# A change to a kernel

A Trainium2 kernel in raw Bass. Each change is traced through the code before it is run; then its result is given, and at the end why.

## The inputs

From the reference program:

~~~python
D_MODEL = 1024
BATCH = 1
SEQ = 2048
DEPTH = 2
CHUNK = 64
D_MIX = D_MODEL
HEAD_DIM = 64
ATT_WIDTH = D_MIX // 2
ATT_HEADS = ATT_WIDTH // HEAD_DIM
ATT_KV_HEADS = ATT_HEADS // 4
ATT_GROUP = ATT_HEADS // ATT_KV_HEADS
KV_WIDTH = ATT_KV_HEADS * HEAD_DIM
WINDOW = 128
WINDOW_CHUNKS = WINDOW // CHUNK
POOL_WIDTH = D_MIX // 4
POOL_WINDOWS = (2, 4, 8, 16)
POOL_GROUPS = len(POOL_WINDOWS)
POOL_GROUP_DIM = POOL_WIDTH // POOL_GROUPS
RET_WIDTH = D_MIX // 4
RET_HEADS = RET_WIDTH // HEAD_DIM
ROPE_BASE = 10000.0
IN_SIZES = (ATT_WIDTH, KV_WIDTH, KV_WIDTH, POOL_WIDTH, RET_WIDTH, RET_WIDTH, RET_WIDTH, RET_WIDTH)
D_IN = sum(IN_SIZES)
IN_SPLITS = [int(s) for s in np.cumsum(IN_SIZES)[:-1]]
N_EXPERTS = 32
N_EXPERT_GROUPS = 8
EXPERTS_PER_GROUP = N_EXPERTS // N_EXPERT_GROUPS
TOP_K = 2
D_EXPERT = D_MODEL // 2
EPS = 1e-6
kernel_name = "hybrid_swa_pool_retention_grouped_moe"
_drawn_inputs = setup_inputs
def setup_inputs(seed: int = 0) -> dict:
    key = jax.random.key(seed)
    ks = jax.random.split(key, 16)
    f32 = jnp.float32
    n = lambda k, shape, sc: jax.random.normal(k, shape, f32) * sc
    return {
        "x": n(ks[0], (BATCH, SEQ, D_MODEL), 1.0),
        "norm_mix": 1.0 + n(ks[1], (DEPTH, D_MODEL), 0.1),
        "w_in": n(ks[2], (DEPTH, D_MODEL, D_IN), D_MODEL ** -0.5),
        "q_norm": 1.0 + n(ks[3], (DEPTH, HEAD_DIM), 0.1),
        "k_norm": 1.0 + n(ks[4], (DEPTH, HEAD_DIM), 0.1),
        "sinks": n(ks[5], (DEPTH, ATT_HEADS), 0.5),
        "pool_w": n(ks[6], (DEPTH, POOL_GROUPS, POOL_GROUP_DIM, POOL_GROUP_DIM), POOL_GROUP_DIM ** -0.5),
        "pool_scale": 1.0 + n(ks[7], (DEPTH, POOL_WIDTH), 0.1),
        "w_out": n(ks[8], (DEPTH, D_MIX, D_MODEL), 0.5 * D_MIX ** -0.5),
        "norm_ffn": 1.0 + n(ks[9], (DEPTH, D_MODEL), 0.1),
        "router_w": n(ks[10], (D_MODEL, N_EXPERTS), D_MODEL ** -0.5),
        "router_b": n(ks[11], (N_EXPERTS,), 0.01),
        "w_gate": n(ks[12], (DEPTH, N_EXPERTS, D_MODEL, D_EXPERT), D_MODEL ** -0.5),
        "w_up": n(ks[13], (DEPTH, N_EXPERTS, D_MODEL, D_EXPERT), D_MODEL ** -0.5),
        "w_down": n(ks[14], (DEPTH, N_EXPERTS, D_EXPERT, D_MODEL), 0.5 * D_EXPERT ** -0.5),
    }
def setup_inputs(seed=0):
    import zlib
    import numpy as np
    out = dict(_drawn_inputs(seed))
    spreads = {}
    factors = {'sinks': 6.636}
    for name, (base, spread) in spreads.items():
        noise = np.random.default_rng([zlib.crc32(name.encode()), seed]).standard_normal(out[name].shape)
        drawn = base * np.exp(spread * noise) if base else spread * noise
        out[name] = __import__('jax').numpy.asarray(drawn.astype(out[name].dtype))
    for name, factor in factors.items():
        out[name] = (out[name] * factor).astype(out[name].dtype)
    return out
~~~

## The kernel

This version passes the check below. Parts that the changes do not touch are left out, as marked.

~~~python
from contextlib import ExitStack
import numpy as np
import concourse.bass as bass
from concourse import mybir
P = 128
SEQ, D, DEPTH = 2048, 1024, 2
TILES = SEQ // P
DC = D // P
DIN = 2048
HD = 64
QW, KVW, UW, RW = 512, 128, 256, 256
Q0, K0, V0 = 0, QW, QW + KVW
# ... lines 13 to 113 left out
    both = lambda a: np.concatenate([a, a], 1)[:, :, None]
# ... lines 115 to 127 left out
def program(nc, x, small, w_in, w_out, w_gate, w_up, w_down, consts_d, rot_d, pads_d, out):
# ... lines 129 to 134 left out
    with ExitStack() as ctx:
# ... lines 136 to 139 left out
        bank = [ctx.enter_context(nc.psum_tensor(f"bank{i}", [P, 512], F32)) for i in range(8)]
# ... lines 141 to 146 left out
        ident, before, ones, causal = (const(n) for n in ("ident", "before", "ones", "causal"))
# ... lines 148 to 249 left out
        sums_ready, pe_sumsq, row_norm = sem("sums_ready"), sem("pe_sumsq"), sem("row_norm")
# ... lines 251 to 266 left out
        sumsq_f, hT_ready = sem("sumsq_f"), sem("hT_ready")
# ... lines 268 to 272 left out
        pe_ykv, kvd_read, ysq_ready, z_ready = sem("pe_ykv"), sem("kvd_read"), sem("ysq_ready"), sem("z_ready")
# ... lines 274 to 358 left out
        def _(e):
# ... lines 360 to 362 left out
            for l in range(DEPTH):
# ... lines 364 to 408 left out
                def clear():
                    if l == 0:
                        wait_alone(e, x_adds, 1)
                        for k in range(-2, PADS // P):
                            e.dma_start(hrows[SEQ + k * P:SEQ + (k + 1) * P, :], h2n).then_inc(pad_rows, 16)
                            if k >= 0:
                                e.dma_start(out[SEQ + k * P:SEQ + (k + 1) * P, :], h2n).then_inc(pad_rows, 16)
                    e.dma_start(table.rearrange("(p n) k -> p (n k)", p=P),
                                pads_d.rearrange("(p n) k -> p (n k)", p=P)).then_inc(table_clear, 16)
                def store_made(i):
                    wait_alone(e, made_ready, l * 8 + i + 1)
                    k = (0, 1, 2, 1, 0, 2, 1, 2)[i]
                    e.dma_start(wt[i * P:i * P + P, :], made[k]).then_inc(made_stored[k], 16)
                def load_block(k):
                    j = k % 7
                    if k >= FACTORED_BLOCKS:
                        n, d = (k - FACTORED_BLOCKS) // 2, 4 * ((k - FACTORED_BLOCKS) % 2)
                    else:
                        n, d = 2 * (k // 7 % 2) + (j == 5), 4 * (j in (1, 5))
                    if k < FACTORED_BLOCKS and j in (2, 3, 4, 6):
                        i = k // 7 % 2 * 4 + {4: 0, 3: 1, 2: 2, 6: 3}[j]
                        src = wt[i * P:i * P + P, :]
                    else:
                        src = w_in[bass.ds(l, 1), n, :, d * 512:(d + 4) * 512].rearrange("o p c -> p (o c)")
                    e.dma_start(ring[k % SLOTS].rearrange("p d c -> p (d c)"), src).then_inc(ring_full[k % SLOTS], 16)
                def store_x(s, b):
                    t0 = l * TILES + s
                    wait_alone(e, x_new, t0 * 2)
                    e.dma_start(out[rows(s - 1), :], xr[1 - b]).then_inc(x_stored, 16)
                    if s < TILES - 1:
                        if s > 1:
                            wait_alone(e, h2T_ready, t0 - 1)
                        wait_alone(e, x_stored, t0 * 16)
                        for a in range(4):
                            e.dma_start(hq[32 * a:32 * a + 32, :].rearrange("p (g c) -> p g c", g=4),
                                        out[rows(s - 1), PIECE * a:PIECE * a + PIECE].rearrange("(g s) c -> s g c", g=4)).then_inc(hq_full, 16)
                def step(s, b, front, back, tail):
                    t0 = l * TILES + s
                    if s == TILES:
                        wait_alone(e, slots_written, (t0 - 2) * 32)
                        wait_alone(e, chosen_ready, l + 1)
                        chosen0 = e.value_load(chosen[0:1, 0:1], min_val=0, max_val=NE - 1)
                        e.dma_start(tab[:, 0, 0, :], table[bass.ds(e.snap(chosen0 * STRIDE), P), :]).then_inc(early_in, 16)
                        wait_alone(e, prod_done, (l + 1) * PRODS)
                        load_weights(chosen0, 0)
                        store_x(TILES - 1, 1 - b)
                    if s in FACTORED:
                        wait_alone(e, prod_done, prod_of(l, s, 0))
                        load_block((s - 2) * 7 + SLOTS)
                    if tail:
                        wait_alone(e, h2n_ready, t0 - 1)
                        if s == TILES:
                            wait_alone(e, rows0_in, h0 + 16)
                        e.dma_start(hrows[rows(s - 2), :], h2n if s <= TILES else hq).then_inc(h_stored, 16)
                    if front:
                        if tail:
                            wait_alone(e, rope_ready, t0 - 1)
                        e.dma_start(rt[b].rearrange("p n h d -> p (n h d)"), rot_d[rows(s), :]).then_inc(rt_full[b], 16)
                        if s == 0:
                            load_rest()
                            wait_alone(e, hT_ready, t0 + 2)
                            load_pieces(2)
                            for i in range(4):
                                store_made(i)
                            wait_alone(e, hT_ready, t0 + 3)
# ... lines 474 to 480 stand in the diff
                    if s == 1:
                        for k, n in enumerate((2, 3, 3)):
                            wait_alone(e, made_stored[k], (l + 1) * n * 16)
                        wait_alone(e, prod_done, whole_prod(l, 2, 1))
                        for k in range(SLOTS):
                            load_block(k)
                        wait_alone(e, prod_done, whole_prod(l, 2, 3))
                        load_x(xr[b], xr_full[b], s)
                    if s in FACTORED:
                        for j in range(1, 7):
                            wait_alone(e, prod_done, prod_of(l, s, j))
                            load_block((s - 2) * 7 + j + SLOTS)
                    if s == TILES - 2:
                        for n in range(2):
                            wait_alone(e, prod_done, whole_prod(l, TILES - 1, n))
                            for k in range(2):
                                load_block(FACTORED_BLOCKS + SLOTS + 2 * n + k)
# ... lines 498 to 503 stand in the diff
                    for g in range(2):
                        for k, w in enumerate((w_gate, w_up)):
                            src = w[bass.ds(l, 1), bass.ds(i, 1), :, :].rearrange("o u (p d) f -> p (o u d) f", d=DC)
                            e.dma_start(wexp[:, b, g, k * 2048:(k + 1) * 2048].rearrange("p (d f) -> p d f", d=4),
                                        src[:, 4 * g:4 * g + 4, :]).then_inc(w_full[g][b], 16)
                    if n is not None:
                        wait_alone(e, down_done, n + 1)
                    for k in range(2):
                        src = w_down[bass.ds(l, 1), bass.ds(i, 1), k * 256:(k + 1) * 256, :]
                        e.dma_start(wexp[:, b, 2, k * 2048:(k + 1) * 2048].rearrange("p (f c) -> p f c", f=2),
                                    src.rearrange("o u (f p) c -> p (o u f) c", p=P)).then_inc(w_full[2][b], 16)
                steps(e, step)
                def load_table(i, slot, full):
                    w, g = WIDTHS[i], GROUPS[i]
                    for a in range(4):
                        e.dma_start(tab[32 * a:32 * a + w // g, i, 0:g, :], table[bass.ds(slot, w), :].rearrange(
                            "(g s) c -> s g c", g=g)).then_inc(full, 16)
                    if BY_ROWS[i]:
                        e.dma_start(tab[:, i, GMAX - 1, :], table[bass.ds(slot, P), :]).then_inc(full, 16)
                def load_table0(slot):
                    e.dma_start(tab0[:, :], table[bass.ds(slot, P), :]).then_inc(tab0_in, 16)
                wait_alone(e, order_ready, l + 1)
                second = e.value_load(order[0:1, 1:2], min_val=0, max_val=NE - 1)
                wait_alone(e, slots_written, (l + 1) * TILES * 32)
                wait_alone(e, h_stored, (l + 1) * TILES * 16)
                load_table(1, e.snap(second * STRIDE), tab_full[1])
                load_weights(second, 1, h0 * 2 + 1)
                load_table0(e.snap(e.value_load(chosen[0:1, 0:1], min_val=0, max_val=NE - 1) * STRIDE))
                R = read_rounds(e, l)
                with e.Fori(0, R) as r:
                    h = e.snap(halves)
                    wait_alone(e, x_adds, h * 2 + 1)
                    def expert(i, half, b, w):
                        n = h * 2 + i
                        wait_alone(e, gu_done, n * 2 + 2)
                        if i == 0:
                            with e.If(r > 0):
                                first = e.value_load(order[0:1, 0:1], min_val=0, max_val=NE - 1)
                                load_table0(e.snap(first * STRIDE + r * w))
                                following = e.value_load(order[0:1, 1:2], min_val=0, max_val=NE - 1)
                                load_table(1, e.snap(following * STRIDE + r * WIDTHS[1]), tab_full[1])
                                load_weights(first, b, n)
                            return
                        if i < NE - 1:
                            following = e.value_load(order[0:1, i + 1:i + 2], min_val=0, max_val=NE - 1)
                            load_table(i + 1, e.snap(following * STRIDE + r * WIDTHS[i + 1]), tab_full[(i + 1) % 4])
                        if i == 1:
                            with e.If(r > 0):
                                load_weights(e.value_load(order[0:1, 1:2], min_val=0, max_val=NE - 1), b, n)
                        else:
                            load_weights(e.value_load(order[0:1, i:i + 1], min_val=0, max_val=NE - 1), b, n)
                    experts(expert)
                    e.reg_add(halves, halves, NE // 2)
            wait_alone(e, x_adds, e.snap(halves) * 2 + 1)
            e.wait_ge(x_stored, DEPTH * TILES * 16)
            e.wait_ge(h_stored, DEPTH * TILES * 16)
            e.wait_ge(table_clear, DEPTH * 16)
            e.wait_ge(pad_rows, PAD_STORES * 16)
        @block.gpsimd
        def _(e):
            e.memset(h2n, 0.0)
            for k in range(2):
                e.memset(v0w[k], 0.0)
            e.memset(kTr, 0.0)
            e.drain().then_inc(x_adds, 1)
# ... lines 569 to 584 left out
            for l in range(DEPTH):
                def step(s, b, front, back, tail):
                    t0 = l * TILES + s
                    o = 1 - b
                    if back:
# ... lines 590 to 593 left out
                    if front:
# ... lines 595 to 599 left out
                        if back:
# ... lines 601 to 615 left out
                        if back:
# ... lines 617 to 650 left out
                    if s == TILES:
                        wait_alone(e, early_in, (l + 1) * 16)
                        wait_alone(e, h_stored, (t0 - 2) * 16)
                        wait_alone(e, hT_ready, (l + 1) * TILES)
# ... lines 655 to 729 left out
        def _(e):
# ... lines 731 to 735 left out
            for l in range(DEPTH):
# ... lines 737 to 777 left out
                def step(s, b, front, back, tail):
# ... lines 779 to 809 left out
                    if back:
# ... lines 811 to 826 left out
                    if back:
# ... lines 828 to 864 left out
                    if tail and not back:
# ... lines 866 to 870 left out
                    if tail and not back:
# ... lines 872 to 876 left out
                    if front and s >= LATE:
                        u_in()
                    if back:
# ... lines 880 to 883 left out
                    if front and s < LATE:
                        u_in()
                    if tail and back and s != TILES:
# ... lines 887 to 891 left out
                    if back:
# ... lines 893 to 901 left out
                    if back:
# ... lines 903 to 973 left out
        def _(e):
# ... lines 975 to 1011 left out
            for l in range(DEPTH):
# ... lines 1013 to 1029 left out
                def turn_of(t):
# ... lines 1031 to 1037 left out
                    e.drain().then_inc(hT_ready, 1)
# ... lines 1039 to 1066 left out
                def qk_sums(s):
                    wait_columns(e.wait_ge, l, s, 0)
                    wait_columns(e.wait_ge, l, s, 1)
                    v.tensor_tensor(sq, rows_of(s)[:, 0:640], rows_of(s)[:, 0:640], ALU.mult)
                    e.drain()
                    v.tensor_reduce(stat[:, 52:62], sq.rearrange("p (h d) -> p h d", h=10), X, ALU.add)
                    e.drain()
                    if s >= LATE:
                        return
                    if s < 2:
                        rstd(stat[:, 52:62], (stat[:, 52:62], HD))
                        return
                    e.wait_ge(sumsq_2, l * TILES + s - 1)
                    rstd(stat[:, 52:63], (stat[:, 52:62], HD), (stat[:, 62:63], D))
                    v.tensor_scalar(stat[:, 1:2], stat[:, 62:63], -1.0, None, ALU.mult).then_inc(r2_ready, 1)
                    h2n_of(s - 1, stat[:, 62:63])
# ... lines 1083 to 1113 left out
                    else:
                        e.wait_ge(h_stored, (l * TILES + s - 1) * 16)
                    v.tensor_scalar(h2n, xr[(s - 1) % 2], factor, None, ALU.mult).then_inc(h2n_ready, 1)
                def norm_2(s):
                    e.wait_ge(sumsq_2, l * TILES + s)
                    rstd(stat[:, 5:6], (stat[:, 4:5], D))
                    v.tensor_scalar(stat[:, 1:2], stat[:, 5:6], -1.0, None, ALU.mult).then_inc(r2_ready, 1)
                    if s < TILES:
                        h2n_of(s, stat[:, 5:6])
                def add_blocks(s):
                    ahead = (s + 1) // 2 % 2
                    e.wait_ge(prod_done, whole_prod(l, 2, 3) if s == 1 else prod_of(l, s, 5))
                    first, second = by_d(blocks_12[ahead]), by_d(blocks_22[ahead])
                    v.tensor_tensor(sums_of[0], by_d(block_21), second, ALU.add)
                    v.tensor_tensor(sums_of[2], first[:, 0:4], by_d(block_21), ALU.subtract)
                    e.drain()
                    v.tensor_tensor(sums_of[1], sums_of[0], first[:, 0:4], ALU.subtract)
                    e.drain()
                    v.tensor_tensor(sums_of[3], first[:, 4:8], sums_of[1], ALU.subtract)
                    e.drain().then_inc(sums_ready, 1)
                def add_x(s, o, k):
                    e.wait_ge(pe_oproj, (l * TILES + s - 1) * 2 + k + 1)
                    if k == 0:
                        e.wait_ge(xr_full[o], half_count(l, s - 1, o))
                    cols = slice(512 * k, 512 * k + 512)
                    v.tensor_tensor(xr[o][:, cols], xr[o][:, cols], bIP[k][:, :], ALU.add).then_inc(x_new, 1)
                def step(s, b, front, back, tail):
                    t0 = l * TILES + s
                    o = 1 - b
                    def h2T_in():
                        if s < TILES:
                            e.wait_ge(hq_full, (l * (TILES - 2) + s - 1) * 64)
                            v.transpose(h2T.rearrange("p d (g n) -> p g d n", g=4), hq)
                        else:
                            e.wait_ge(pe_h2T, l * 2 + s - TILES + 1)
                            v.tensor_copy(h2T[:, 0:4], bA[:, :].rearrange("p (d n) -> p d n", d=4))
                        e.drain().then_inc(h2T_ready, 1)
                    if s == 0:
                        if l > 0:
                            v.tensor_copy(first_at[:, 0:1], tab[:, NE - 1, GMAX - 1, 0:1])
                            e.drain()
                            v.tensor_scalar(spots[0], const("entries"), first_at[:, 0:1], None, ALU.is_equal).then_inc(last_spots, 1)
                        e.wait_ge(gmix8_full, (l + 1) * 16)
                        e.wait_ge(pe_x0, l + 1)
                        v.tensor_tensor(by_d(whole_hT(0))[:, 4:8], bD[:, :].rearrange("p (d n) -> p d n", d=4),
                                        bc(gmix8[:, 4:8].unsqueeze(2), [P, 4, P]), ALU.mult)
                        e.drain().then_inc(hT_ready, 1)
                        begin_layer()
                        e.wait_ge(sumsq_f, l * TILES + 1)
                        rstd(stat[:, 0:1], (xss[:, 0:1], D))
                        e.nop().then_inc(row_norm, 1)
                        hT_of(1)
                        qk_sums(0)
                        qk_scaled(0)
                        for i in range(4):
                            make(i)
                        hT_of(2)
                        for i in range(4, 8):
                            make(i)
                        e.wait_ge(made_stored[1], (l + 1) * 48)
                        qkr_turn(0)
                        hT_of(3)
                    if s == 1:
                        for k, n in enumerate((2, 3, 3)):
                            e.wait_ge(made_stored[k], (l + 1) * n * 16)
# ... lines 1179 to 1185 stand in the diff
                    if back:
                        e.wait_ge(pe_scores, t0)
                        for k in range(2):
                            v.tensor_tensor(iT.rearrange("p (j a) n -> p a j n", a=2)[:, k],
                                            (bE, bF)[k][:, 0:256].rearrange("p (j n) -> p j n", j=2),
                                            bc(causal.unsqueeze(1), [P, 2, P]), ALU.mult)
                        e.drain().then_inc(inner_ready, 1)
                        if isinstance(s, int) and s == 1:
                            for k in range(2):
                                v.memset((bC, bD)[k][:, :].rearrange("p (g c n) -> p g c n", g=2, c=2)[:, :, 0, 64:128], -3e38)
                            e.drain()
                        for k in range(2):
                            v.tensor_reduce(stat[:, 8 + 4 * k:12 + 4 * k], (bC, bD)[k][:, :].rearrange("p (g n) -> p g n", g=4),
                                            X, ALU.max)
                        e.drain()
                        v.tensor_tensor(stat[:, 8:16], stat[:, 8:16], sink, ALU.max)
                        e.drain()
# ... lines 1203 to 1208 stand in the diff
                        else:
                            norm_2(TILES)
                            e.wait_ge(pe_numbers, l + 1)
                            spot(0)
                    if s == TILES:
                        add_x(TILES - 1, b, 1)
                    if back:
                        e.wait_ge(tanh_gate, t0)
                        v.scalar_tensor_tensor(out=sg, in0=eg, scalar=1.0, in1=rows_of(s - 1)[:, RG0:RG0 + RW],
                                               op0=ALU.add, op1=ALU.mult).then_inc(silu_ready, 1)
                        e.wait_ge(exp_done, t0)
                        v.tensor_tensor(stat[:, 24:32], stat[:, 24:32], stat[:, 40:48], ALU.add)
                        e.drain()
                        v.reciprocal(stat[:, 24:32], stat[:, 24:32])
                        e.drain()
                        v.tensor_tensor(pr.rearrange("p a g n -> p (a g) n"), pr.rearrange("p a g n -> p (a g) n"),
                                        bc(stat[:, 24:32].unsqueeze(2), [P, 8, P]), ALU.mult).then_inc(probs_ready, 1)
                    if front and back and s < LATE:
                        qk_scaled(s)
                    if back:
                        e.wait_ge(pe_ykv, t0)
                        v.tensor_tensor(kv, bB[:, 0:128].rearrange("p (j e) -> p j e", j=2), state[o], ALU.add)
                        e.drain().then_inc(kvd_read, 1)
                        v.tensor_tensor(state[b], kv, bc(const("gamma").unsqueeze(2), [P, 2, HD]), ALU.mult)
                    if s in FACTORED:
                        finish_columns(s, 1)
                    if back:
                        e.wait_ge(ysq_ready, t0)
                        v.tensor_reduce(stat[:, 48:52], ysq.rearrange("p a j e -> p (a j) e"), X, ALU.add)
                        e.drain()
                        if s + 3 < TILES:
                            e.wait_ge(pe_sumsq, l * (TILES - 1) + s + 3)
                            rstd(zrf, (stat[:, 48:52], HD), (bB[:, 256:260], D))
                        elif front and s >= LATE:
                            rstd(stat[:, 48:62], (stat[:, 48:62], HD))
                        else:
                            rstd(zr, (stat[:, 48:52], HD))
                        factors = stat[:, 48:52] if front and s >= LATE else zr
                        for k in range(2):
                            v.tensor_tensor(z[:, k], (bE, bF)[k][:, 256:384].rearrange("p (h e) -> p h e", h=2),
                                            bc(factors[:, 2 * k:2 * k + 2].unsqueeze(2), [P, 2, HD]), ALU.mult)
                        e.drain().then_inc(z_ready, 1)
                    if front and s >= LATE:
                        qk_scaled(s)
                    if s == TILES:
                        h2T_in()
                        norm_2(TILES - 1)
                    if tail and s < TILES:
                        route(l, s, b)
                    elif s > TILES:
                        pick_experts(l, s)
                    if s == TILES:
                        pick_experts(l, s)
                    if s in FACTORED:
                        finish_columns(s, 2)
                    if s > 0 and s + 3 < TILES:
                        norm_of(s + 3)
                    if back and tail and s < TILES - 1:
                        place(l, s, b)
                    if s > 0 and s + 3 < TILES:
                        turn_of(s + 3)
                    if back and s < TILES - 1:
                        add_x(s, o, 0)
                        if s == TILES - 2:
                            choose()
# ... lines 1274 to 1284 left out
                    elif tail and not back:
# ... lines 1286 to 1494 left out
        def _(e):
# ... lines 1496 to 1506 left out
            for l in range(DEPTH):
# ... lines 1508 to 1531 left out
                def step(s, b, front, back, tail):
# ... lines 1533 to 1535 left out
                    def whole(t, n, part=(0, DC)):
                        if part[0] == 0:
                            if 0 < t < WHOLE and n == 0:
                                e.wait_ge(hT_ready, l * TILES + t + 1)
                            if t == TILES - 1:
                                e.wait_ge(hT_ready, (l + 1) * TILES)
                                e.wait_ge(x_new, (t0 - 2) * 2 + n % 2 + 1)
                            elif n >= 2:
                                e.wait_ge(act_out, whole_out(l, t, n - 2))
                            elif t > 0:
                                e.wait_ge(act_out, whole_out(l, t - 1, n + 2))
                        hT = by_d(whole_hT(t))
                        for d in range(*part):
                            if t == 0 and n == 0 and d == 4:
                                e.wait_ge(hT_ready, l * TILES + 1)
                            if t == 0 and n == 0 and d < 4:
                                e.wait_ge(first_half, l * 4 + d + 1)
                            if t == 0 and n < 2 and d % 2 == 0:
                                e.wait_ge((win0_full, win1_full)[n][d // 2], (l + 1) * 16)
                            if t == 0 and n > 1 and d == 0:
                                e.wait_ge(win_full[n], (l + 1) * 16)
                            if t < WHOLE:
                                weights = win[:, n, d]
                            else:
                                k = FACTORED_BLOCKS + 2 * n + d // 4
                                if d % 4 == 0:
                                    e.wait_ge(ring_full[k % SLOTS], slot_full(l, k))
                                weights = ring[k % SLOTS][:, d % 4]
                            i = mm(bIP[n % 2][:, :], hT[:, d], weights, start=(d == 0), stop=(d == DC - 1))
                        if part[1] == DC:
                            i.then_inc(prod_done, 1)
                    def factor(j):
# ... lines 1568 to 1570 left out
                        if j == 0:
                            e.wait_ge(hT_ready, l * TILES + second + 1)
# ... lines 1573 to 1593 left out
                    def fill(u):
                        if s == 1:
                            whole(2, u // 2, (u % 2 * 4, u % 2 * 4 + 4))
                        if s in FACTORED and u < 7:
                            factor(u)
                        if s in (TILES - 2, TILES - 1) and u in (0, 2, 3, 6):
                            m = (0, 2, 3, 6).index(u)
                            whole(TILES - 1, 2 * (s - TILES + 2) + m // 2, (m % 2 * 4, m % 2 * 4 + 4))
                    def sumsq(t):
                        e.wait_ge(sumsq_f, l * TILES + t + 1)
                        e.wait_ge(hT_ready, l * TILES + t)
                        if back and s > 1:
                            e.wait_ge(kvd_read, t0 - 1)
                        for a in range(4):
                            i = mm(bB[32 * a:32 * a + 32, 256:260], const("fold"), xss, start=True, stop=True)
                        i.then_inc(pe_sumsq, 1)
# ... lines 1610 to 1620 left out
                    def rank(t0, bank=bE):
                        e.wait_ge(picks_ready, t0 - 1)
                        mm(bank[:, 384:416], before, pick, start=True, stop=True)
                        mm(bank[:, 416:448], ones, pick, start=True, stop=True).then_inc(pe_rank, 1)
                    def h2T_turn(o):
                        for d in range(DC):
                            dst = (bA, bB)[d // 4][:, (d % 4) * P:(d % 4) * P + P]
                            for a in range(4):
                                at = a * PIECE + d * 32
                                i = mm(dst[32 * a:32 * a + 32], xr[o][:, at:at + 32], ident, start=True, stop=True)
                        i.then_inc(pe_h2T, 1)
                    def project(t1, o, k, part):
                        for n in range(*part):
                            d = (4, 5, 0, 1, 2, 3, 6, 7)[n]
                            if n == 0:
                                e.wait_ge(wout_full, (l + 1) * 16)
                                wait_alone(e, pool_ready, t1)
                            if n == 2:
                                e.wait_ge(attn_ready, t1)
                            if n == 6:
                                e.wait_ge(ycT_ready, t1)
                            i = mm(bIP[k][:, :], dT[o][:, d - 4] if d in (4, 5) else mixT[:, d],
                                   wout[:, d, 512 * k:512 * k + 512], start=(n == 0), stop=(n == DC - 1))
                        if part[1] == DC:
                            i.then_inc(pe_oproj, 1)
                    def router_parts():
                        e.wait_ge(h2T_ready, t0 - 1)
                        if s >= TILES:
                            e.wait_ge(h2T_half, l * 2 + s - TILES + 1)
                        for d in range(DC):
                            i = mm(bA[32 * (d % 4):32 * (d % 4) + 32, 0:P], rw[:, d], h2T[:, d], start=(d < 4), stop=(d >= 4))
                        i.then_inc(pe_parts, 1)
                    def router_fold():
                        e.wait_ge(parts_read, t0 - 1)
                        mm(bA[:, 256:288], logits4, const("fold"), start=True, stop=True).then_inc(pe_router, 1)
                    if s == TILES:
                        e.wait_ge(act_out, whole_out(l, TILES - 1, 2))
                        project(t0 - 1, b, 0, (0, DC))
                        e.wait_ge(kvd_read, t0 - 1)
                        rank(t0 - 1, bA)
                        e.wait_ge(act_out, whole_out(l, TILES - 1, 3))
                    def banks_free():
                        if not first:
                            e.wait_ge(pT_ready, t0 - 1)
                            e.wait_ge(ycT_ready, t0 - 1)
                        if tail:
                            e.wait_ge(rank_read, t0 - 2 if s == TILES else t0 - 1)
                    if s == TILES:
                        banks_free()
                        e.wait_ge(qk_ready, t0)
                        for j in range(4):
                            tr(bC[:, j * P:(j + 1) * P], qn[:, j * P:(j + 1) * P])
                        for g in range(2):
                            tr(bD[:, g * P:(g + 1) * P], kn[:, g * P:(g + 1) * P])
                        e.wait_ge(rope_ready, t0)
                        for j in range(4):
                            i = tr(bE[:, j * P:(j + 1) * P], rk_last[:, j * P:(j + 1) * P])
                        i.then_inc(pe_qkrT, 1)
                    def fold(j):
                        e.wait_ge(par_full, (l + 1) * 16)
                        e.wait_ge(wout_full, (l + 1) * 16)
                        e.wait_ge(maps_ready, l + 1)
                        for k in range(2):
                            i = mm((bC, bD, bE, bF)[2 * j + k][:, :], pw[:, j], wout[:, 4 + j, 512 * k:512 * k + 512], start=True, stop=True)
                        i.then_inc(pe_fold, 1)
# ... lines 1686 to 1693 stand in the diff
                        whole(1, 1)
                        fold(0)
                        fold(1)
                        whole(1, 2)
                        u_turn()
                        whole(1, 3)
                        sumsq(3)
                    fill(0)
                    fill(1)
                    if s == TILES:
                        project(t0 - 1, b, 1, (0, 4))
                    if back:
                        if first:
                            e.wait_ge(uT_ready, t0)
                        if s == TILES:
                            e.wait_ge(last_turned, l + 1)
                        else:
                            banks_free()
                            e.wait_ge(qkr_turned, l * (TILES - 1) + s)
                        for g in range(2):
                            for c in range(2):
                                for a in range(2):
                                    ph = slice(64 * a, 64 * a + 64)
                                    q = qT[ph, c, g].rearrange("p j n -> p (j n)")
                                    at = (2 * g + c) * P
                                    dst = (bC, bD)[a]
                                    if c == 0:
                                        f = kTr[ph, g].rearrange("p c r n -> p (c r) n")
                                        keys = f[:, o:4 - o:3 - 2 * o]
                                    else:
                                        keys = kTr[ph, g, :, o]
                                    mm(dst[:, at:at + P].rearrange("p (c n) -> p c n", c=2), q, keys, start=True, stop=True)
                        if not first:
                            e.wait_ge(attn_ready, t0 - 1)
                            e.wait_ge(z_ready, t0 - 1)
                        for j in range(2):
                            for a in range(2):
                                ph = slice(64 * a, 64 * a + 64)
                                mm((bE, bF)[a][:, j * P:(j + 1) * P], rT[ph, 2 + j], rT[ph, j], start=True, stop=True)
                        for j in range(2):
                            for a in range(2):
                                ph = slice(64 * a, 64 * a + 64)
                                i = mm(y_at(a, j), rT[ph, j], state[o][ph, j], start=False, stop=False, skip_group_check=True)
                        i.then_inc(pe_scores, 1)
                    if s == TILES:
                        project(t0 - 1, b, 1, (4, DC))
                    if tail and not back:
                        e.wait_ge(x_new, (t0 - 1) * 2)
                        e.wait_ge(kvd_read, t0 - 1)
                        h2T_turn(b)
                        mm(bF[:, 0:P], ones, causal, start=True, stop=True).then_inc(pe_numbers, 1)
                    fill(2)
                    fill(3)
# ... lines 1747 to 1753 stand in the diff
                        keys_of = rk_last[:, 256:512] if s == TILES else rk
                        for h in range(4):
                            ph = slice(64 * (h % 2), 64 * (h % 2) + 64)
                            mm(bB[ph, 64 * (h // 2):64 * (h // 2) + 64], keys_of[:, 64 * h:64 * h + 64],
                               rv[:, 64 * h:64 * h + 64], start=True, stop=True)
                        e.wait_ge(inner_ready, t0)
                        for a in range(2):
                            for j in range(2):
# ... lines 1762 to 1767 stand in the diff
                        router_fold()
                    if s == TILES:
                        for k in range(2):
                            e.wait_ge(x_new, (t0 - 2) * 2 + k + 1)
                            project(t0, o, k, (0, 2))
# ... lines 1773 to 1779 stand in the diff
                            e.wait_ge(uT_ready, t0 + 1)
                        for a in range(2):
                            for g in range(4):
                                i = tr((bC, bD)[a][:, g * P:(g + 1) * P], pr[:, a, g])
                        i.then_inc(pe_pT, 1)
                    fill(6)
                    if back:
                        e.wait_ge(pT_ready, t0)
                        e.wait_ge(vw_ready, t0)
                        e.wait_ge(z_ready, t0)
                        for g in range(2):
                            for c in range(2):
                                for a in range(2):
                                    ph = slice(64 * a, 64 * a + 64)
                                    val = (v0w[o] if c == 0 else rows_of(s - 1)[:, V0:V0 + KVW])[:, 64 * g:64 * g + 64]
                                    dst = bF[ph, :].rearrange("p (j n) -> p j n", j=4)[:, 2 * g:2 * g + 2, 64 * c:64 * c + 64]
                                    i = mm(dst, val, prT[:, a, 2 * g + c], start=True, stop=True)
                        i.then_inc(pe_pv, 1)
                        e.wait_ge(yc_ready, t0)
                        for j in range(2):
                            i = tr(bE[:, j * P:(j + 1) * P], yc[:, j * P:(j + 1) * P])
                        i.then_inc(pe_ycT, 1)
                    fill(7)
                    if back and s < TILES - 1:
                        for k in range(2):
                            if s == 1:
                                e.wait_ge(act_out, whole_out(l, 2, 2 + k))
                            elif s in FACTORED:
                                e.wait_ge(*((dve_out, dve_of(l, s, 2)) if k else (act_out, act_of(l, s, 3))))
                            else:
                                e.wait_ge(act_out, whole_out(l, TILES - 1, k))
                            project(t0, o, k, (0, DC))
                            if k == 0 and tail:
                                rank(t0)
                    elif s == TILES:
                        project(t0, o, 0, (2, 6))
                        router_parts()
                        project(t0, o, 0, (6, DC))
                        router_fold()
                        project(t0, o, 1, (2, DC))
                        rank(t0)
                    elif tail:
                        if not back:
                            rows_turn(e.snap(turns))
                            add_spots(0)
                            idle_products(7)
                            e.wait_ge(rank_read, t0 - 1)
                            rank(t0)
                            idle_products(4)
                            add_spots(1).then_inc(pe_rows0, 1)
                            idle_products(7)
                def rows_turn(turn):
                    wait_alone(e, rows0_in, turn * 16 + 16)
                    for d in range(DC):
                        dst = (bC, bIP1)[d // 4][:, d % 4 * P:d % 4 * P + P]
                        for a in range(4):
                            at = a * PIECE + d * 32
                            j = mm(dst[32 * a:32 * a + 32], rows0[:, at:at + 32], ident, start=(d % 4 == 0), stop=True,
                                   skip_group_check=True)
                    return j
                def add_spots(k):
                    e.wait_ge(columns_ready, l * 2 + k + 1)
                    e.wait_ge(spots_ready, l * 2 + k + 1)
                    for d in range(DC):
                        j = mm((bC, bIP1)[d // 4][:, d % 4 * P:d % 4 * P + P], by_column[k][:, d * P:d * P + P], spots[k], start=False, stop=True, skip_group_check=True)
# ... lines 1845 to 1928 left out
~~~

## The check

Each version is built for the chip and then run in the instruction-level simulator with its race detector on. The run must end, and the outputs must be finite and agree with the reference within bounds. A version can fail by a data race, a semaphore race, a deadlock, NaN or inf, wrong values, a read of memory that it has not written, or a refusal by the build. The simulator fills memory that was never written with NaN and refuses most reads of bytes that still belong to an earlier tile.

## Change 1, to the kernel above

~~~diff
--- before.py
+++ after.py
@@ -474,7 +474,6 @@
                             load_pieces(3)
                             for i in range(4, 8):
                                 store_made(i)
-                            clear()
                         if tail:
                             wait_alone(e, x_stored, (t0 - 1) * 16)
                             load_x(xr[b], xr_full[b], s)
@@ -498,6 +497,8 @@
                     if s + 4 < TILES:
                         wait_alone(e, hT_ready, t0 + 4)
                         load_pieces(s + 4)
+                    if s == 0:
+                        clear()
                     if back and s != TILES - 1:
                         store_x(s, b)
                 def load_weights(i, b, n=None):
@@ -1179,7 +1180,7 @@
                     if s == TILES:
                         add_x(TILES - 1, b, 0)
                         place(l, TILES - 1, o, bA)
-                    if front and back:
+                    if front and back and s > 1:
                         qk_sums(s)
                     if s in FACTORED:
                         finish_columns(s, 0)
@@ -1203,6 +1204,8 @@
                         v.tensor_scalar(stat[:, 16:24], stat[:, 8:16], -1.0, None, ALU.mult)
                         v.tensor_tensor(stat[:, 32:40], sink, stat[:, 8:16], ALU.subtract)
                         e.drain().then_inc(neg_max, 1)
+                    if s == 1:
+                        qk_sums(s)
                     if tail and s != TILES:
                         if back:
                             h2T_in()
@@ -1686,8 +1689,12 @@
                     if s == 0:
                         whole(0, 0)
                         whole(0, 1)
-                        sumsq(1)
-                        whole(0, 2)
+                        if l == 0:
+                            sumsq(1)
+                        whole(0, 2, (0, 4))
+                        if l > 0:
+                            sumsq(1)
+                        whole(0, 2, (4, DC))
                         whole(0, 3)
                         whole(1, 0)
                         sumsq(2)
@@ -1747,7 +1754,7 @@
                     fill(4)
                     if tail and s != TILES:
                         router_parts()
-                    if back and s + 3 < TILES:
+                    if 1 < s < TILES - 3:
                         sumsq(s + 3)
                     if back:
                         rv = rows_of(s - 1)[:, RV0:RV0 + RW]
@@ -1762,6 +1769,9 @@
                                 hh = 2 * j + a
                                 i = mm(y_at(a, j), iT[:, hh], rv[:, 64 * hh:64 * hh + 64], start=False, stop=True, skip_group_check=True)
                         i.then_inc(pe_ykv, 1)
+                    if s == 1:
+                        fill(5)
+                        sumsq(4)
                     if front and back:
                         u_turn()
                     if tail and s != TILES:
@@ -1773,7 +1783,8 @@
                         e.wait_ge(rank_read, t0 - 1)
                         e.wait_ge(kvd_read, t0)
                         h2T_turn(b)
-                    fill(5)
+                    if s != 1:
+                        fill(5)
                     if back:
                         e.wait_ge(probs_ready, t0)
                         if front:
~~~

### Trace

1. The diff, hunk by hunk.
 - SP queue: `clear()` leaves the place after `store_made(7)` and goes after `load_pieces(4)` in step 0. It touches `h2n` (read), `hrows`, `out`, `table`, `pad_rows`, `table_clear`.
 - VectorE: `qk_sums(1)` no longer stands before the scores block (`s > 1` is added).
 - VectorE: `qk_sums(1)` now follows `neg_max`. It touches `sq` and `stat[:, 52:62]`.
 - TensorE, step 0: for l = 1, `sumsq(1)` goes between the halves of `whole(0, 2)`. It touches `bB[:, 256:260]`, `bIP[0]`, `pe_sumsq`.
 - TensorE: the old `sumsq(s + 3)` now runs for 2 <= s <= 12, where it ran for 1 <= s <= 12.
 - TensorE: at s = 1, `fill(5)` and `sumsq(4)` follow the `pe_ykv` increment.
 - TensorE: the old `fill(5)` is skipped at s = 1.

2. `clear()`. Can the later place starve a waiter that SP itself needs? SP now passes `wait_alone(e, hT_ready, t0 + 4)` first. That count comes from `hT_of(3)`, at the end of VectorE's step 0. Between, VectorE waits for sums, columns and `made_stored[1]` at (l + 1) * 48; all eight `store_made` calls still stand before the wait. The printed step 0 on VectorE names neither `pad_rows` nor `table_clear`. The first printed overwrite of `h2n` after the memset is `h2n_of`, called from `qk_sums(2)` and later; its guard for the first rows is in lines left out. The six stores for l = 0 and the one table store per layer are all still issued, so the final counts are unchanged. For l = 1 the table store only moves later, farther from the previous layer's reads. No printed line makes trouble here.

3. `qk_sums(1)`. It waits for columns 0 and 1 of row 1. Those come from `whole(1, 0)` and `whole(1, 1)`, which TensorE issues in step 0. At s < 2 it ends at `rstd(stat[:, 52:62], (stat[:, 52:62], HD))` and increments nothing, so no other engine waits on an increment of its own. The statements now ahead of it use `stat` columns 8 to 24 and 32 to 40, not 52 to 62. Its consumer `qk_scaled(1)` stands after the `probs_ready` product, still later. At s = 1 nothing of `finish_columns` is between, if step 1 is not in `FACTORED`, whose members are left out. Whether `sq` shares bytes with another buffer is also left out. The printed lines give no fault.

4. `whole(0, 2)` in halves. First half, d = 0..3: `part[0] == 0` takes the `act_out` wait for n - 2 = 0, and `win_full[2]` is waited for at d = 0. Second half, d = 4..7: the t = 0 waits inside the loop apply to n < 2 or d = 0, so none is due. `start` is at d = 0, `stop` at d = 7, and `prod_done` rises once, under `part[1] == DC`.
 `sumsq(1)` starts its own group in the open gap. The Trainium skill (PSUM) says that a first matmul clears the bits of its whole bank over the quadrants it writes. The group open is in `bIP[0]` and `sumsq` writes `bB`, so the partial sum survives provided the two names are different banks; the list of names is left out.
 Circular wait for l = 1? `hT_of(1)` needs `sumsq(1)`, which now follows an `act_out` of column 0. VectorE raises `row_norm` before `hT_of(1)`, so row 0's evacuation has its factor. `win_full[2]` comes from SP's loads; `load_rest()` stands before SP's wait on `hT_ready` t0 + 2, though its body is left out. No cycle is visible.

5. `sumsq(4)` at s = 1. The counts first: `pe_sumsq` rises for t = 1, 2, 3 in step 0, then for 4 in step 1. VectorE's wait in step 1 is `e.wait_ge(pe_sumsq, l * (TILES - 1) + s + 3)`, that is 4 for l = 0. It comes after the `kv` work and `ysq_ready`, and TensorE issues `sumsq(4)` without any printed wait on VectorE's later work. The number agrees and no deadlock appears.

6. Now the memory. `sumsq(4)` writes `bB[32 * a:32 * a + 32, 256:260]` for a = 0..3, all four quadrants of bank `bB`. The `kv` products just ahead write `bB[ph, 0:128]`, and `i.then_inc(pe_ykv, 1)` then releases VectorE:
 `e.wait_ge(pe_ykv, t0)` followed by `v.tensor_tensor(kv, bB[:, 0:128]..., state[o], ALU.add)` and `e.drain().then_inc(kvd_read, 1)`.
 So from the release until `kvd_read` reaches t0, VectorE may be reading `bB`. Formerly `sumsq(4)` stood ahead of the `kv` products on the same queue, before the release. Does anything hold it back in the new place?

7. Candidates, with l = 0, s = 1, t0 = 1.
 - The guard inside: `if back and s > 1: e.wait_ge(kvd_read, t0 - 1)`. At s = 1 it is skipped, and its value t0 - 1 = 0 would name the step before anyway.
 - `fill(5)` is `whole(2, 2, (4, 8))`. `part[0]` is 4 and t = 2, so it contains no wait at all. It takes time but gives no order.
 - `e.wait_ge(hT_ready, l * TILES + t)` asks for 4, which `hT_of(3)` gives in step 0, before the read.
 - `e.wait_ge(sumsq_f, l * TILES + t + 1)` asks for 5; its producer is left out. Could that increment follow `kvd_read` of step 1? The old code answers: `sumsq(4)` then stood ahead of the products that raise `pe_ykv`. Had `sumsq_f` = 5 needed `kvd_read` = 1, which needs `pe_ykv` = 1, the passing version would have hung. So this wait cannot order the write after the read.
 Could the read come after the write instead? VectorE's printed waits ahead of it include `tanh_gate`, `exp_done` and `pe_ykv`; none of these is raised by TensorE after `sumsq(4)`. `qk_scaled(1)` is left out, and only an unseen wait there could do it. The wait on `pe_sumsq` comes after the `kv` read.

8. Columns 0:128 and 256:260 are different bytes, so is that enough? The Trainium skill (PSUM) states that a TensorE write and a VectorE read of one bank and quadrant at the same time collide even at disjoint columns, and that the hardware does not arbitrate. The kernel keeps to this elsewhere: `h2T_turn(b)` in `bB` is preceded by `e.wait_ge(kvd_read, t0)`, and `sumsq` for s > 1 by its own `kvd_read` wait. For s = 2, `sumsq(5)` waits for `kvd_read` = 1 and still precedes its own `kv` products, so only step 1 of each layer is exposed.

9. The remaining place: `u_turn()` and the later products now follow `sumsq(4)`, so they wait for `sumsq_f` = 5. That increment preceded `pe_ykv` in the old order, so it cannot depend on them.

10. Weighing. The moves on SP and VectorE show no fault in the printed lines, and the split product keeps its flags and counts. The unordered pair is TensorE's `sumsq(4)` write to `bB` and VectorE's `kv` read of `bB` in step 1, with layer 0 meeting it first. The likely first failure is a PSUM bank conflict reported as a data race. The remaining doubt is an ordering hidden in `qk_scaled`, or a detector that compares bytes only.

Verdict before the run: it fails with a data race (chance of passing: 15 in 100).

### Result

The version failed with a data race.

~~~text
PsumBankConflict: PSUM bank conflict (core 0): PE WRITE(bank1) and the earlier DVE READ(bank1) both use PSUM bank 1, partitions 0-31, and nothing orders them: the earlier instruction is DVE instruction #84 and engine PE is only synchronized with DVE instructions through #83.
Prior Instruction I-14793 : DVE TensorScalarPtr wait:S[pe_sumsq]>=3 out=[dt.float32@newton_set:[[48, 128], [1, 4]]] in=[dt.float32@bank1_set+256:[[512, 128], [1, 4]], 0.0009765625, 0.000001] op0=AluOpType.mult reverse0=False op1=AluOpType.add reverse1=False apply_transpose=False is_tensor_scalar_addr=False is_scalar_tensor_tensor=False is_tensor_tensor_scan=False negate_second_output=False 
Current Instruction I-23714 :  PE Matmult out=[dt.float32@bank1_set:[[512, 64], [1, 64]]] in=[dt.float32@arena_set+7680:[[26048, 128], [1, 64]], dt.float32@arena_set+13708:[[26048, 128], [1, 64]]] start_tensor_calc=True stop_tensor_calc=True tile_size=(128, 64) tile_position=(0, 0) 
~~~

## Trying a fix

The earlier party is VectorE: after `pe_sumsq` >= 3 it reads `bB[:, 256:260]`, four columns at 1/1024, in layer 0 the row factor that `hT_of(3)` needs. The later party is TensorE's 64-column product into bank 1, `bB[ph, 0:64]`, the first `kv` product of step 1. Step 6 chose another pair. Formerly `sumsq(4)` stood ahead of that product, and its `e.wait_ge(hT_ready, l * TILES + t)`, 4, came after the read. Moving the call took this order away. The `kv` products need that wait themselves; it is available before VectorE's scores work. The same slip remains at the new place: `sumsq(4)` writes `bB` without awaiting the `kv` read. It needs `kvd_read` at t0, best after the `pe_pT` increment, where `probs_ready` and `uT_ready` have already been passed.

~~~diff
--- before.py
+++ after.py
@@ -1760,4 +1760,6 @@
                         rv = rows_of(s - 1)[:, RV0:RV0 + RW]
                         keys_of = rk_last[:, 256:512] if s == TILES else rk
+                        if s == 1:
+                            e.wait_ge(hT_ready, l * TILES + 4)
                         for h in range(4):
                             ph = slice(64 * (h % 2), 64 * (h % 2) + 64)
@@ -1772,5 +1774,4 @@
                     if s == 1:
                         fill(5)
-                        sumsq(4)
                     if front and back:
                         u_turn()
@@ -1794,4 +1795,7 @@
                                 i = tr((bC, bD)[a][:, g * P:(g + 1) * P], pr[:, a, g])
                         i.then_inc(pe_pT, 1)
+                        if s == 1:
+                            e.wait_ge(kvd_read, t0)
+                            sumsq(4)
                     fill(6)
                     if back:
~~~

The `hT_ready` wait restores an order that the passing version had at the same place, so it adds no cycle. `kvd_read` closes the second pair in `bB`. VectorE reaches it after `probs_ready` and before its own wait on `pe_sumsq`, and TensorE issues `sumsq(4)` before waiting for `z_ready`, so no printed cycle arises; counts are unchanged. The remaining risks are a wait in the left-out `qk_scaled`, or another order that the earlier `sumsq_f` wait supplied. Passing is likely. Chance of passing: 77 in 100.

The patched version passed the check.

The run confirms that both waits together pass the check (no chip run); no run tested either hunk alone. It is a cure: `hT_ready` orders the row-3 read before the `kv` products, though it also awaits the transposition. Given up are the freedom of the `kv` products to run before it, and the place of `sumsq(4)` right after `fill(5)`; its `sumsq_f` wait stays behind the products. That the read belongs to `hT_of(3)` is likely, since its body is left out.

## Why change 1 failed

The rule, in the message and in the Trainium skill (PSUM): a TensorE write and a VectorE read of one bank and quadrant must be ordered, disjoint columns included. Before the change, the wait inside the earlier `sumsq(4)` call supplied that order. A chip on which the two overlap raises a collision and the read can get wrong data, so a chip is exposed (not run).

The trace in hindsight. The forecast was right, but by another pair, so the cause was wrong. Steps 6 to 8 found the bank, yet paired `sumsq(4)` with the `kv` read.

Step 10 is false in "The unordered pair is TensorE's `sumsq(4)` write": the products before it conflict first. Its forecast of a PSUM bank conflict reported as a data race came true. Step 7 quoted the moved `hT_ready` wait for 4 without asking what it had protected in its old place. Its list of VectorE's printed waits ahead of the `kv` read leaves out `pe_scores`, which TensorE raises before `sumsq(4)`, so that omission changes nothing.

Step 2's "six stores" rests on `PADS`, which is left out; the printed loop gives 2 + 2 * (PADS // P).

The pair that the trace named looks real from the printed lines but was not reported; the patched version orders it by `e.wait_ge(kvd_read, t0)`. The doubt about a bytes-only detector is settled: it checks banks.

To carry over. When a call with waits inside is moved later on an engine's queue, list those waits and check every access it used to precede, above all writes to the same PSUM bank, against the accesses those waits covered.
